# A change to a kernel

A Trainium2 kernel in raw Bass. Each change is traced through the code before it is run; then its result is given, and at the end why.

## The inputs

From the reference program:

~~~python
D_MODEL = 1024
BATCH = 1
SEQ = 512
DEPTH = 2
N_A = DEPTH // 2
N_B = DEPTH - N_A
POOL_WINDOWS = (2, 4, 8, 16)
N_POOL_GROUPS = len(POOL_WINDOWS)
GROUP_CH = D_MODEL // N_POOL_GROUPS
HEAD_DIM = 64
N_Q_HEADS = D_MODEL // HEAD_DIM
N_KV_HEADS = 4
Q_PER_KV = N_Q_HEADS // N_KV_HEADS
WINDOW = 128
BLOCK = 128
ROPE_THETA = 10000.0
ATTN_SCALE = 1.0 / math.sqrt(HEAD_DIM)
NEG_INF = -1e30
D_FF = 2816
CONV_WIDTH = 3
RMS_EPS = 1e-6
N_MIXERS = 2
N_A_LAYERS = (DEPTH + 1) // 2
N_B_LAYERS = DEPTH // 2
NORM_EPS = 1e-5
D_FF_2 = 4 * D_MODEL
N_MOD = 6
S5_WIDTH = D_MODEL
S5_GROUP = 16
S5_GROUPS = S5_WIDTH // S5_GROUP
S5_STATE = 64
S5_CHUNK = 128
S5_DT_MIN = 0.001
S5_DT_MAX = 0.1
M2_D_INNER = 2 * D_MODEL
M2_HEADDIM = 64
M2_HEADS = M2_D_INNER // M2_HEADDIM
M2_GROUPS = 4
M2_HPG = M2_HEADS // M2_GROUPS
M2_STATE = 128
M2_CONV = 4
M2_CHUNK = 128
M2_CONV_DIM = M2_D_INNER + 2 * M2_GROUPS * M2_STATE
M2_IN_DIM = M2_D_INNER + M2_CONV_DIM + M2_HEADS
M2_DT_MIN = 0.001
def setup_inputs(seed=0):
    out = dict(first_inputs(seed))
    for name, value in second_inputs(seed + 1).items():
        if name != "x":
            out[name + "_2"] = value
    return out
def setup_inputs(seed=0):
    import zlib
    import numpy as np
    out = dict(_drawn_inputs(seed))
    spreads = {}
    factors = {'ffn_conv_b': 3.481,
     'norm_mix_g_2': 5.718,
     'norm_mlp_g_2': 3.869,
     's5_lambda_re_2': 64.0,
     's5_lambda_im_2': 64.0,
     's5_log_dt_2': 64.0,
     's5_b_re_2': 64.0,
     's5_b_im_2': 64.0,
     's5_c_re_2': 64.0,
     's5_c_im_2': 64.0,
     's5_b_glu_2': 8.0,
     'm2_conv_b_2': 43.194,
     'm2_d_2': 52.16,
     'm2_norm_g_2': 25.917}
    for name, (base, spread) in spreads.items():
        noise = np.random.default_rng([zlib.crc32(name.encode()), seed]).standard_normal(out[name].shape)
        drawn = base * np.exp(spread * noise) if base else spread * noise
        out[name] = jnp.asarray(drawn.astype(out[name].dtype))
    for name, factor in factors.items():
        out[name] = (out[name] * factor).astype(out[name].dtype)
    return out
~~~

## The kernel

This version passes the check below. Parts that the changes do not touch are left out, as marked.

~~~python
from contextlib import ExitStack, contextmanager
import numpy as np
import concourse.bass as bass
from concourse import mybir
P = 128
T = 512
D = 1024
DC = D // P
FF = 2816
FC = FF // P
FH = FC // 2
MC = 4 * D // P
MH = MC // 2
DI = 2 * D
ZC = DI // P
XC = (DI + 2 * 4 * P) // P
NH2 = DI // 64
NB = T // P
# ... lines 19 to 21 left out
NEG = -1e30
# ... lines 23 to 49 left out
for _name, _cols in [
# ... lines 51 to 54 left out
    ("m2_conv_b", XC), ("m2_d", ZC), ("m2_norm", ZC), ("dt_bias", 1), ("a_log", 1), ("sinks", 16),
# ... lines 56 to 62 left out
TWO_PI_C = 2 * np.pi - TWO_PI_A - TWO_PI_B
MAGIC = 1.5 * 2 ** 23
UPPER = 2 * P + 64 + 4 * P
# ... lines 66 to 69 left out
    def after(self, k=1):
# ... lines 71 to 84 left out
def build(nc, weights, ada, vecs, consts, x_in, pos_in, s5_b, s5_c, out, stop=None):
    f32, f32r, i32 = mybir.dt.float32, mybir.dt.float32r, mybir.dt.int32
    ALU, ACT, AX = mybir.AluOpType, mybir.ActivationFunctionType, mybir.AxisListType
    ADD, SUB, MUL, MAX = ALU.add, ALU.subtract, ALU.mult, ALU.max
    at = [16512]
    def place(name, cols, dt=f32, offset=None):
        if offset is None:
            offset, at[0] = at[0], at[0] + (cols * 4 + 31) // 32 * 32
        return nc.alloc_sbuf_tensor_at(name, [P, cols], dt, offset=offset)
    KB = 1024
# ... lines 95 to 104 left out
    tg, tv, gl = place("tg", 2 * T), place("tv", 2 * T), place("gl", 2 * T)
    sq, sqsum, rstd = place("sq", 2 * T), place("sqsum", T), place("rstd", T)
# ... lines 107 to 109 left out
    ident, perm, ones = place("ident", P), place("perm", P), place("ones", P)
    at[0] = (at[0] + 31) // 32 * 32
    W0 = at[0]
    assert W0 + 5 * KB + 512 <= 229344, W0
    ada_w, ada_acc = place("ada_w", TILE, offset=A0 + 56 * KB), place("ada_acc", 2 * P, offset=W0 + 2 * KB)
    PW = 16 + T
    hp = place("pool_h", DC * PW, offset=A0)
    win = [place("pool_s0", 2 * PW, offset=H0), place("pool_s1", 2 * PW, offset=H0 + 5 * KB)]
    edge = place("pool_edge", 4 * 16, offset=H0 + 12 * KB)
    dd_hi, dd_lo = place("pool_d_hi", DC * T, f32r, offset=A0 + 20 * KB), place("pool_d_lo", DC * T, f32r, offset=A0 + 40 * KB)
    cosT, sinT = place("cos", T, offset=A0 + 16 * KB), place("sin", T, offset=A0 + 18 * KB)
    kdup = place("kdup", 4 * (P + T), offset=A0 + 20 * KB)
    posi = place("posi", T, i32, offset=W0 + 3 * KB)
    v_tok = place("v_tok", (NB + 1) * 256, offset=A0 + 48 * KB)
    s_sb = place("s_sb", 2 * 1024, offset=A0)
    p_t = place("p_t", 2 * 1024, offset=A0 + 8 * KB)
    masks = place("masks", 4 * P, offset=W0)
    mx = place("mx", 6 * 8, offset=W0 + 5 * KB)
    q = f
    cos5, sin5, turn5 = (place(n, 32 * P, offset=A0 + 16 * KB * k) for k, n in enumerate(("cos5", "sin5", "turn5")))
    b_raw, b_bar = place("b_raw", 2048, offset=A0 + 48 * KB), place("b_bar", 2048, offset=A0 + 56 * KB)
    b_tmp = turn5[:, 0:1024]
    b_t = b_raw
    c_mat = place("c_mat", 3072, offset=S0)
    small = place("small", 32 * 32, offset=W0)
    w5 = [[place(f"s5_w{u}{k}", T, offset=H0 + (4 * u + k) * 2 * KB) for k in range(4)] for u in range(2)]
    p5 = [[place(f"s5_p{u}{k}", T, offset=(H0 + (8 + 4 * u + k) * 2 * KB)) for k in range(4)] for u in range(2)]
    ub = sq
    bu5 = [place(f"s5_bu{u}", 2 * T, offset=A0 + (36 + 4 * u) * KB) for u in range(2)]
    g5 = [[place(f"s5_g{u}{k}", T, offset=A0 + (32 + 12 * u + 2 * k) * KB) for k in range(2)] for u in range(2)]
    zt, xbc = place("zt", ZC * T, offset=A0), place("xbc", XC * T, offset=A0 + 32 * KB)
    xdt, xdtd = place("xdt", NB * T, offset=H0), place("xdtd", NB * T, offset=H0 + 8 * KB)
    prev = place("prev", 3 * T, offset=H0 + 16 * KB)
# ... lines 143 to 150 stand in the diff
    acs_t, dt_t, decay, diag = (sq[:, k * P:(k + 1) * P] for k in range(4))
    ps = nc.psum_tensor("ps", [P, 8 * T], f32).__enter__()
    def bank(b, cols=T, p0=0, p1=P, off=0):
        return ps[p0:p1, b * T + off:b * T + off + cols]
    NORM, MOD = 4, 5
    def v(name, col=0, p=P):
        a, n = VECS[name]
        if isinstance(col, int):
            assert col < n
            return vec[0:p, a + col:a + col + 1]
        return vec[0:p, bass.ds(col + a, 1)]
# ... lines 162 to 164 left out
    def chunk(t, c, n=1):
        return t[:, c * T:(c + n) * T] if isinstance(c, int) else t[:, bass.ds(c * T, n * T)]
    def as3(ap, a):
        return ap.rearrange("p (a b) -> p a b", a=a)
    sems = {}
    def sem(name):
        if name not in sems:
            sems[name] = nc.semaphore(name).__enter__()
        return sems[name]
# ... lines 174 to 201 left out
    def _(sp):
# ... lines 203 to 205 left out
        sp.dma_start(edge[:, :], consts[:, 2 * P:2 * P + 64]).then_inc(sem("edge_landed"), 16)
# ... lines 207 to 212 left out
        for name, tiles, width, _ in phases:
# ... lines 214 to 223 left out
            if name == "pool":
                sp.dma_start(ident[:, :], consts[:, 0:P]).then_inc(sem("ident_landed"), 16)
                sp.dma_start(perm[:, :], consts[:, P:2 * P]).then_inc(sem("perm_landed"), 16)
                sp.dma_start(masks[:, :], consts[:, 2 * P + 64:UPPER]).then_inc(sem("masks_landed"), 16)
# ... lines 228 to 237 left out
    def _(pe):
# ... lines 239 to 288 left out
        def norm_sum_matmul():
# ... lines 290 to 293 left out
            nc.tensor.matmul(bank(NORM), ones[:, :], sqsum[:, :], start=True, stop=True).then_inc(norm_sum, 1)
# ... lines 295 to 305 left out
        def rope_pair():
            for s in range(2):
                pe.wait_ge(sem("qraw"), C["qraw"].after())
                nc.tensor.matmul(bank(6 + s), perm[:, :], chunk(tg, s), start=True, stop=True).then_inc(sem("rot"), 1)
# ... lines 310 to 312 left out
        for grp in range(4):
# ... lines 314 to 332 left out
        for k_ in ("act", "dve"):
            pe.wait_ge(acc_free[k_], freed[k_]["kproj"])
# ... lines 335 to 338 left out
        for n in range(NB):
# ... lines 340 to 348 left out
        pe.wait_ge(sem("ident_landed"), 16)
        pe.wait_ge(sem("rope_done"), 10)
        pe.wait_ge(sem("k_copied"), 2)
        UNITS = 4 * NB
        def scores(i):
# ... lines 354 to 356 left out
            for hh in range(4):
                h = 4 * gkv + hh
                p0, c0, k0 = 64 * (h % 2), (h // 2) * T + n * P, gkv * (P + T) + n * P
                last = nc.tensor.matmul(bank(hh % 2, 256, off=256 * (hh // 2)), q[p0:p0 + 64, c0:c0 + P],
                                        kdup[p0:p0 + 64, k0:k0 + 256], start=True, stop=True)
# ... lines 362 to 364 left out
        for i in range(UNITS):
# ... lines 366 to 370 left out
            for kb_ in range(2):
                for hh in range(4):
                    o = (i % 2) * 1024 + hh * 256 + kb_ * P
                    last = nc.tensor.transpose(bank(2 + kb_, P, off=hh * P), s_sb[:, o:o + P], ident[:, :])
# ... lines 375 to 381 left out
            for par in range(2):
                for kb_ in range(2):
                    o, v0 = (i % 2) * 1024 + kb_ * 512 + par * 256, (n + kb_) * 256 + gkv * 64
                    last = nc.tensor.matmul(as3(bank(6, 256, 64 * par, 64 * par + 64), 2), v_tok[:, v0:v0 + 64],
                                            as3(p_t[:, o:o + 256], 2), start=(kb_ == 0), stop=(kb_ == 1))
# ... lines 387 to 397 left out
        for half in range(2):
            pe.wait_ge(sem("b_bar_done"), half + 1)
            for j in range(DC):
                last = nc.tensor.transpose(bank(6 + j // 4, P, off=(j % 4) * P),
                                           b_bar[:, half * 1024 + j * P:half * 1024 + (j + 1) * P], ident[:, :])
            last.then_inc(sem("b_t_psum"), 1)
            pe.wait_ge(sem("b_t_done"), half + 1)
        for k_ in ("act", "dve"):
            pe.wait_ge(acc_free[k_], freed[k_]["s5_glu"])
        pe.wait_ge(sem("c_ready"), 1)
        S = {"bu": Count(1), "ub": Count(), "h": Count(), "y": Count(2)}
        def inputs5(j):
# ... lines 410 to 412 left out
            for i in range(4):
                rhs = ub[32 * i:32 * i + 32, j * P:(j + 1) * P]
                for half in range(2):
                    last = nc.tensor.matmul(bank(i, P, off=half * P),
# ... lines 417 to 437 left out
        with rounds(pe, NB - 1, *[(c, DC) for c in S.values()]):
# ... lines 439 to 455 left out
        for k_ in ("act", "dve"):
            pe.wait_ge(acc_free[k_], freed[k_]["m2_dt"])
        linear_tile("m2_dt", DC, 1, h_hi, h_lo, h_ready, 56)
        pe.wait_ge(sem("dt_copied"), 1)
        phase("m2_z", DC, 2, h_hi, h_lo, h_ready, 56)
        pe.wait_ge(sem("acs_done"), 1)
        for k_, row in enumerate((acs_row, dt_row)):
            for c in range(NB):
                last = nc.tensor.transpose(bank(6, 32, off=k_ * P + c * 32), row[0:32, c * P:(c + 1) * P], ident[0:32, 0:32])
# ... lines 465 to 470 stand in the diff
        pe.wait_ge(sem("cdec_done"), 1)
        for grp in range(4):
            Bf, Cf = 16 + grp, 20 + grp
            blk = lambda ch, c: xbc[:, ch * T + c * P:ch * T + (c + 1) * P]
            for c in range(NB):
                for q_ in range(4):
                    last = nc.tensor.transpose(bank(c, P, off=q_ * P), blk(4 * grp + q_, c), ident[:, :])
# ... lines 478 to 480 left out
            for c in range(NB - 1):
                last = nc.tensor.transpose(bank(4, P, off=c * P), blk(Bf, c), ident[:, :])
            last.then_inc(sem("bt_done"), 1)
            for c in range(NB):
                last = nc.tensor.matmul(bank(5, P, off=c * P), blk(Bf, c), blk(Cf, c), start=True, stop=True)
            last.then_inc(sem("cb_done"), 1)
            pe.wait_ge(sem("bt_copied"), grp + 1)
            for c in range(NB - 1):
                pe.wait_ge(sem("xdtd_done"), 3 * grp + c + 1)
                nc.tensor.matmul(bank((6, 7, 4)[c]), b_tok[:, c * P:(c + 1) * P], xdtd[:, c * T:(c + 1) * T],
# ... lines 491 to 507 stand in the diff
                        pe.wait_ge(sem("y_summed"), pair - 1)
                    for c in range(1, NB):
# ... lines 510 to 525 stand in the diff
                pe.wait_ge(sem("gsq_done"), 4 * grp + q_ + 1)
                last = nc.tensor.matmul(bank(4), ones[:, :], chunk(ea, q_ % 2), start=(q_ == 0), stop=(q_ == 3))
                last.then_inc(sem("gsum_done"), 1)
        phase("m2_out", ZC, 1, a_hi, a_lo, sem("y_split"), 0)
        norm_sum_matmul()
        if stop == "x7":
            return
        mlp(1)
    @block.scalar
    def _(act):
# ... lines 536 to 538 left out
        def split_hi():
# ... lines 540 to 545 left out
            nc.scalar.activation(w_hi[:, u * TILE:(u + 1) * TILE], raw[:, u * TILE:(u + 1) * TILE],
                                 ACT.Copy).then_inc(w_hi_done, 1)
# ... lines 548 to 577 left out
        def split_norm(dst, shift=None):
            for c in range(DC):
                act.wait_ge(hf_done, C["hf"].after())
                b = 0.0 if shift is None else shift(c)
                nc.scalar.activation(chunk(dst, c), chunk(tg, c % 2), ACT.Identity, bias=b).then_inc(h_hi_done, 1)
# ... lines 583 to 591 left out
        for c in range(DC):
            act.wait_ge(sem("pool_df"), c + 1)
            nc.scalar.activation(chunk(dd_hi, c), chunk(f, c), ACT.Copy).then_inc(sem("pool_dhi"), 1)
        norm_start()
        for grp in range(4):
# ... lines 597 to 599 left out
            for m in range(2):
                ins = nc.scalar.activation(chunk(f, 2 * grp + m), bank(2 * (grp % 2) + m), ACT.Identity,
                                           scale=v("pool_scale", 2 * grp + m))
            ins.then_inc(pool_out, 1)
# ... lines 604 to 611 left out
        def ffn(layer):
            wcol, bcol = 3 * 2 * FC * layer, 2 * FC * layer
            hidden = Count()
            def conv_glu(u):
                j = hidden.now()
                for m, t in ((0, tg), (1, tv)):
# ... lines 618 to 622 left out
                nc.scalar.activation(chunk(gl, u), chunk(tg, u), ACT.Gelu_apprx_tanh).then_inc(gelu_done, 1)
                act.wait_ge(prod_done, C["prod"].after())
                nc.scalar.activation(chunk(a_hi, slot.now()), chunk(gl, u), ACT.Copy).then_inc(a_hi_done, 1)
# ... lines 626 to 628 left out
            def copy_out(u):
                nc.scalar.activation(chunk(f, out_chunk.now()), bank(2 * u), ACT.Copy).then_inc(acc_free["act"], 1)
# ... lines 631 to 658 left out
        def copy_raw(u):
            for m in range(2):
                act.wait_ge(rope_done, C["qraw"].now())
                nc.scalar.activation(chunk(tg, m), bank(2 * u + m), ACT.Copy).then_inc(qraw, 1)
# ... lines 663 to 666 left out
        for m in range(2):
            nc.scalar.activation(chunk(tg, m), bank(2 * (g.n % 2) + m), ACT.Copy).then_inc(qraw, 1)
        for m in range(2):
            act.wait_ge(rope_done, m + 1)
            for half in range(2):
                dst0 = (2 * m + half) * (P + T) + P
                for to in range(2):
                    ins = nc.scalar.activation(kdup[64 * to:64 * to + 64, dst0:dst0 + T],
                                               sq[64 * half:64 * half + 64, m * T:(m + 1) * T], ACT.Copy)
            ins.then_inc(sem("k_copied"), 1)
# ... lines 677 to 679 left out
        for n in range(NB):
            ins = nc.scalar.activation(v_tok[:, (n + 1) * 256:(n + 2) * 256], bank(n, 256), ACT.Copy)
        ins.then_inc(sem("v_copied"), 1)
# ... lines 683 to 685 left out
        def exps(i):
            b = (i % 2) * 24
            act.wait_ge(sem("nm_ready"), i + 1)
            for hh in range(4):
                o = (i % 2) * 1024 + hh * 256
                nc.scalar.activation(s_sb[:, o:o + 256], s_sb[:, o:o + 256], ACT.Exp,
                                     bias=mx[:, b + 4 + hh:b + 5 + hh], accum_out=mx[:, b + 12 + hh:b + 13 + hh])
            nc.scalar.activation(mx[:, b + 16:b + 20], mx[:, b + 8:b + 12], ACT.Exp).then_inc(sem("exp_done"), 1)
        exps(0)
        for i in range(4 * NB):
# ... lines 696 to 699 left out
            nc.scalar.activation(p_t[:, (i % 2) * 1024:(i % 2) * 1024 + 512], bank(2), ACT.Copy).then_inc(sem("pt_a"), 1)
            if i + 1 < 4 * NB:
                exps(i + 1)
            act.wait_ge(sem("o_done"), i + 1)
            nc.scalar.activation(as3(h_hi[:, :], DC)[:, 2 * gkv:2 * gkv + 2, n * P:(n + 1) * P],
                                 as3(bank(6, 256), 2), ACT.Copy).then_inc(sem("o_hi"), 1)
        o_chunk = Count()
        def copy_f(u):
            for m in range(2):
                square(bank(2 * u + m), m)
            for m in range(2):
                ins = nc.scalar.activation(chunk(f, o_chunk.now() + m), bank(2 * u + m), ACT.Copy)
            ins.then_inc(acc_free["act"], 1)
# ... lines 713 to 727 left out
        def copy_u(u):
            for m in range(2):
                ins = nc.scalar.activation(chunk(f, u_chunk.now() + m), bank(2 * u + m), ACT.Copy)
            ins.then_inc(acc_free["act"], 1)
            u_chunk.after(2)
        u_chunk = Count()
        nc.scalar.activation(sv(0), vs("log_dt", 0, 32), ACT.Exp).then_inc(sem("s5_dt"), 1)
        act.wait_ge(sem("s5_angles"), 1)
        nc.scalar.activation(sv(6), sv(1), ACT.Exp)
# ... lines 737 to 743 left out
        for half in range(2):
            act.wait_ge(sem("b_t_psum"), half + 1)
            nc.scalar.activation(b_t[:, half * 1024:(half + 1) * 1024], ps[:, 6 * T:8 * T], ACT.Copy).then_inc(sem("b_t_done"), 1)
        S = {"done": Count(), "used": Count(2)}
        act.wait_ge(sem("turns_used"), 1)
        nc.scalar.activation(as3(ub[:, :], DC), as3(f[:, :], DC)[:, :, 0:P], ACT.Copy).then_inc(sem("ub_ready"), DC)
        def block5(b):
            for j in range(DC):
# ... lines 752 to 754 left out
                nc.scalar.activation(as3(bu5[j % 2][:, :], 4), as3(ps[:, 0:4 * T], 4)[:, :, 0:2 * P],
                                     ACT.Copy).then_inc(sem("bu_copied"), 1)
                if b is not None:
                    nc.scalar.activation(ub[:, j * P:(j + 1) * P], f[:, bass.ds(b * P + (j * T + P), P)],
                                         ACT.Copy).then_inc(sem("ub_ready"), 1)
        with rounds(act, NB - 1, *[(c, DC) for c in S.values()]) as b:
            block5(b)
        block5(None)
        act.wait_ge(sem("y5_read"), NB * DC + 2)
        for c in range(DC):
# ... lines 765 to 768 left out
            nc.scalar.activation(chunk(h_hi, c), chunk(gl, c % 2), ACT.Copy).then_inc(h_hi_done, 1)
        oc, xw = Count(), Count(freed["dve"]["s5_glu"])
        def glu(u):
            j = oc.now()
            nc.scalar.activation(chunk(tg, u), bank(2 * u), ACT.Identity, bias=v("b_glu", j)).then_inc(sem("glu_pre"), 1)
# ... lines 774 to 783 left out
        def mlp(layer):
            ar = Count(4 * FH + 2 * MH * layer)
            rsq = Count(2 * MH * layer)
            def relu(u):
                act.wait_ge(a_ready, ar.now(2))
                nc.scalar.activation(chunk(tg, u), bank(2 * u), ACT.Relu)
                nc.scalar.activation(chunk(tv, u), bank(2 * u + 1), ACT.Relu).then_inc(acc_free["act"], 1)
                for t in (tg, tv):
                    act.wait_ge(sem("relu_sq"), rsq.after())
                    nc.scalar.activation(chunk(a_hi, hc.now()), chunk(t, u), ACT.Copy).then_inc(a_hi_done, 1)
# ... lines 794 to 819 left out
        nc.scalar.activation(tg[0:32, 0:T], bank(2 * (g.n % 2), T, 0, 32), ACT.Identity, bias=v("dt_bias", 0, 32)).then_inc(sem("dt_copied"), 1)
        nc.scalar.activation(small32, v("a_log", 0, 32), ACT.Exp).then_inc(sem("a_exp"), 1)
        g.after()
        act.wait_ge(sem("dt_abs"), 1)
        nc.scalar.activation(tg[0:32, T:2 * T], gl[0:32, 0:T], ACT.Exp, scale=-1.0).then_inc(sem("dt_exp"), 1)
        act.wait_ge(sem("dt_onep"), 1)
        nc.scalar.activation(tv[0:32, 0:T], tv[0:32, T:2 * T], ACT.Ln).then_inc(sem("dt_ln"), 1)
        zc = Count()
        def silu_z(u):
            nc.scalar.activation(chunk(zt, zc.now()), bank(2 * u), ACT.Silu).then_inc(sem("xbc_done"), 1)
            nc.scalar.activation(chunk(zt, zc.now() + 1), bank(2 * u + 1), ACT.Silu).then_inc(acc_free["act"], 1)
# ... lines 831 to 837 stand in the diff
        nc.scalar.activation(decay, decay, ACT.Exp)
        nc.scalar.activation(cdec[:, :], bank(7, P), ACT.Exp, scale=float(D)).then_inc(sem("cdec_done"), 1)
        xc, xd, fd, gc = Count(), Count(ZC // 2), Count(freed["dve"]["m2_xbc"]), Count(2 * FH * 2)
        def conv_silu(u):
            act.wait_ge(sem("xbc_done"), xd.now(2))
            for m, t in ((0, tg), (1, tv)):
                nc.scalar.activation(chunk(t, u), bank(2 * u + m), ACT.Identity, scale=v("m2_conv_w", xc.now() + (3 * XC + m)),
                                     bias=v("m2_conv_b", xc.now() + m)).then_inc(conv_pre, 1)
            split_hi()
            act.wait_ge(gate_conv, gc.after())
            nc.scalar.activation(chunk(xbc, xc.now()), chunk(tg, u), ACT.Silu).then_inc(sem("xbc_done"), 1)
            act.wait_ge(acc_free["dve"], fd.after())
            nc.scalar.activation(chunk(xbc, xc.now() + 1), chunk(tv, u), ACT.Silu).then_inc(sem("xbc_done"), 1)
            xc.after(2)
            xd.after(2)
        tiles("m2_xbc", conv_silu, (xc, 2), (xd, 2), (fd, 1), (gc, 1), splits=True)
# ... lines 854 to 868 stand in the diff
                    act.wait_ge(sem("y_summed"), 4 * (grp + 1))
                else:
                    act.wait_ge(sem("gsum_done"), 4 * grp + q_ - 1)
                nc.scalar.activation(chunk(ea, q_ % 2), chunk(yg, q_), ACT.Square).then_inc(sem("gsq_done"), 1)
            act.wait_ge(sem("gsum_done"), 4 * (grp + 1))
            nc.scalar.activation(rstd[:, :], bank(4), ACT.Sqrt, bias=EPS_B, scale=D / 512.0).then_inc(sem("gstd_done"), 1)
            for q_ in range(4):
                act.wait_ge(sem("y_normed"), 4 * grp + q_ + 1)
                nc.scalar.activation(chunk(a_hi, 4 * grp + q_), chunk(yg, q_), ACT.Copy).then_inc(sem("y_hi"), 1)
# ... lines 878 to 890 left out
    def _(dve):
        g, split = Count(), Count()
        C = {k: Count() for k in ("norm", "step", "hi", "lo", "conv", "a_hi", "x", "qraw", "ada", "landed")}
        def mark(ins):
            ins.then_inc(dve_step, 1)
            return C["step"].after()
        def split_lo():
# ... lines 898 to 901 left out
            o = slice(u * TILE, (u + 1) * TILE)
            nc.vector.tensor_tensor(w_lo[:, o], raw[:, o], w_hi[:, o].bitcast(f32), SUB).then_inc(w_split, 1)
        def ada_product():
            dve.wait_ge(ada_landed, C["landed"].after(16))
            dve.wait_ge(ada_used, C["ada"].after())
            for i in range(2 * DC):
                k, o = i // 2, slice(i % 2 * P, i % 2 * P + P)
                w, c = ada_w[:, k * 2 * P + i % 2 * P:k * 2 * P + i % 2 * P + P], cond[:, k:k + 1]
                if k == 0:
                    ins = nc.vector.tensor_scalar(ada_acc[:, o], w, c, None, MUL)
                else:
                    dve.wait_ge(dve_step, C["step"].now(1))
                    ins = nc.vector.scalar_tensor_tensor(ada_acc[:, o], w, c, ada_acc[:, o], MUL, ADD)
                if i < 2 * DC - 1:
                    mark(ins)
            ins.then_inc(ada_summed, 1)
# ... lines 918 to 940 left out
        def norm_x(gains, dst_hi, dst_lo, shift=None):
            def lo(c):
                dve.wait_ge(h_hi_done, C["hi"].after())
                C["lo"].after()
                args = (chunk(dst_lo, c), chunk(tg, c % 2))
                if shift is None:
                    ins = nc.vector.tensor_tensor(*args, chunk(dst_hi, c).bitcast(f32), SUB)
                else:
                    ins = nc.vector.scalar_tensor_tensor(*args, shift(c), chunk(dst_hi, c).bitcast(f32), ADD, SUB)
                ins.then_inc(h_ready, 1)
            for c in range(DC):
                dve.wait_ge(h_ready, C["lo"].now())
                nc.vector.scalar_tensor_tensor(chunk(tg, c % 2), chunk(x, c), gains(c), rstd[:, :],
# ... lines 954 to 970 left out
        hp3 = as3(hp[:, :], DC)
# ... lines 972 to 975 left out
        w3 = [as3(w[:, :], 2) for w in win]
        def pool_lo(grp):
            for c in (2 * grp, 2 * grp + 1):
                dve.wait_ge(sem("pool_dhi"), c + 1)
                nc.vector.tensor_tensor(chunk(dd_lo, c), chunk(f, c), chunk(dd_hi, c).bitcast(f32), SUB).then_inc(pool_d, 1)
        for grp in range(4):
# ... lines 982 to 991 left out
            e = edge[:, grp * 16:(grp + 1) * 16].rearrange("p (o a) -> p o a", o=1).broadcast_to([P, 2, 16])
            last = mark(nc.vector.tensor_tensor(src[:, :, 16:32], src[:, :, 16:32], e, MUL))
            dve.wait_ge(dve_step, last)
            for k in range(2):
                nc.vector.scalar_tensor_tensor(chunk(f, 2 * grp + k), src[:, k, 16:], 1.0 / w, hp3[:, 2 * grp + k, 16:],
                                               MUL, SUB).then_inc(sem("pool_df"), 1)
# ... lines 998 to 1010 left out
        def ffn(layer):
            wcol = 3 * 2 * FC * layer
            hidden = Count()
            def conv_glu(u):
                j = hidden.now()
                for s in (1, 2):
                    for m, t in ((0, tg), (1, tv)):
# ... lines 1018 to 1021 left out
                        ins = nc.vector.scalar_tensor_tensor(
                            t[:, u * T + s:(u + 1) * T], ps[:, (2 * u + m) * T:(2 * u + m) * T + T - s],
                            v("conv_w", j + (wcol + (2 - s) * 2 * FC + m * FC)), t[:, u * T + s:(u + 1) * T], MUL, ADD)
                        if s == 1:
                            mark(ins)
                        else:
                            ins.then_inc(gate_conv if m == 0 else acc_free["dve"], 1)
                split_lo()
                dve.wait_ge(a_hi_done, C["a_hi"].after())
                nc.vector.tensor_tensor(chunk(a_lo, slot.now()), chunk(gl, u), chunk(a_hi, slot.now()).bitcast(f32),
                                        SUB).then_inc(a_ready, 1)
# ... lines 1033 to 1057 left out
        def chain(ins):
            dve.wait_ge(dve_step, mark(ins))
# ... lines 1060 to 1087 left out
        def soften(i):
# ... lines 1089 to 1094 left out
            nc.vector.scalar_tensor_tensor(sb4, as3(ps[:, 0:1024], 4), 0.125, mask4, MUL, ADD).then_inc(sem("s_read"), 1)
# ... lines 1096 to 1109 left out
        def output_lo(i):
# ... lines 1111 to 1113 left out
            nc.vector.tensor_tensor(as3(h_lo[:, :], DC)[dst], as3(bank(6, 256), 2), as3(h_hi[:, :], DC)[dst].bitcast(f32),
                                    SUB).then_inc(sem("o_split"), 1)
# ... lines 1116 to 1171 left out
        TS(12, sv(6), 1.0, 3e38, SUB, ALU.min)
        TT(13, sv(1), sv(4), ALU.is_equal)
        TT(11, sv(11), sv(12), SUB)
# ... lines 1175 to 1192 left out
        TT(16, sv(16), sv(17), SUB)
        TT(16, sv(16), sv(14), MUL)
        dve.wait_ge(sem("b_landed"), 16)
        wide = lambda k: sv(k).rearrange("p (a o) -> p a o", o=1).broadcast_to([P, 32, 32])
        t3 = lambda ap: as3(ap, 32)
        br, bi_ = t3(b_raw[:, 0:1024]), t3(b_raw[:, 1024:2048])
        for half, (x_, y_, op) in enumerate(((br, bi_, SUB), (bi_, br, ADD))):
# ... lines 1200 to 1204 left out
        tok = vs("tok", 0, P).rearrange("p (o t) -> p o t", o=1).broadcast_to([P, 32, P])
        phi = sv(10).rearrange("p (a o) -> p a o", o=1).broadcast_to([P, 32, P])
        chain(nc.vector.tensor_tensor(as3(turn5[:, :], 32), tok, phi, MUL))
        chain(nc.vector.tensor_scalar(cos5[:, :], turn5[:, :], MAGIC, MAGIC, ADD, SUB))
        nc.vector.tensor_tensor(turn5[:, :], turn5[:, :], cos5[:, :], SUB).then_inc(sem("turns_done"), 1)
# ... lines 1210 to 1214 left out
        S = {"bu": Count(1), "v": Count(), "scan": Count(1), "carry": Count(2), "y": Count(2)}
        cs = lambda t, j: as3(t[:, j * T:(j + 1) * T], 4)
        def rotate_in(j):
            w = [as3(t[:, :], 4) for t in w5[j % 2]]
            b4 = as3(bu5[j % 2][:, :], 4)
# ... lines 1220 to 1225 left out
        def scan(j):
            dve.wait_ge(sem("carry"), S["carry"].now(1))
            S["carry"].after()
            for half in range(2):
                dve.wait_ge(sem("v_ready"), S["v"].after())
                for i in range(4):
                    s_ = 4 * j + i
                    ins = nc.vector.tensor_tensor_scan(
                        g5[j % 2][half][:, i * P:(i + 1) * P], sv(6)[:, s_:s_ + 1].broadcast_to([P, P]),
                        w5[j % 2][2 * half][:, i * P:(i + 1) * P], sv(18 + half)[:, s_:s_ + 1], MUL, ADD)
            ins.then_inc(sem("scanned"), 1)
# ... lines 1237 to 1257 left out
        with rounds(dve, NB - 1, *[(c, DC * (2 if k == "v" else 1)) for k, c in S.items()]) as b:
            block5(b, True)
        block5(NB - 1, False)
        dve.wait_ge(sem("carry"), 2 + DC * NB)
        for c in range(DC):
            dve.wait_ge(h_hi_done, C["hi"].after())
            C["lo"].after()
            nc.vector.tensor_tensor(chunk(h_lo, c), chunk(gl, c % 2), chunk(h_hi, c).bitcast(f32), SUB).then_inc(h_ready, 1)
        oc, gp_ = Count(), Count()
        def glu(u):
            dve.wait_ge(sem("glu_pre"), gp_.after(2))
            chain(nc.vector.tensor_tensor(chunk(tg, u), chunk(tg, u), chunk(tv, u), MUL))
            xx = chunk(x, oc.now())
            nc.vector.scalar_tensor_tensor(xx, chunk(tg, u), mod[:, bass.ds(oc.now() + 16, 1)], xx, MUL, ADD).then_inc(acc_free["dve"], 1)
# ... lines 1272 to 1277 left out
        def mlp(layer):
            fa = Count(freed["act"][f"mlp{layer}_in_a"])
            def squared(u):
                dve.wait_ge(acc_free["act"], fa.after())
                for t in (tg, tv):
                    nc.vector.tensor_tensor(chunk(t, u), chunk(t, u), chunk(t, u), MUL).then_inc(sem("relu_sq"), 1)
                for t in (tg, tv):
                    dve.wait_ge(a_hi_done, C["a_hi"].after())
                    nc.vector.tensor_tensor(chunk(a_lo, hc.now()), chunk(t, u), chunk(a_hi, hc.now()).bitcast(f32), SUB).then_inc(a_ready, 1)
# ... lines 1287 to 1304 left out
        r32 = slice(0, 32)
        V, E_, L, W_, Ab = tg[r32, 0:T], tg[r32, T:2 * T], tv[r32, 0:T], tv[r32, T:2 * T], gl[r32, 0:T]
# ... lines 1307 to 1314 left out
        chain(nc.vector.tensor_scalar(W_, W_, 1.0, None, SUB))
# ... lines 1316 to 1320 left out
        chain(nc.vector.tensor_tensor(L, L, W_, MUL))
        chain(nc.vector.scalar_tensor_tensor(dt_row[r32, :], V, 0.0, L, MAX, ADD))
        dve.wait_ge(sem("a_exp"), 1)
        chain(nc.vector.tensor_scalar(Ab, dt_row[r32, :], small32, -1.0, MUL, MUL))
        for c in range(NB):
            o = slice(c * P, (c + 1) * P)
            chain(nc.vector.tensor_tensor_scan(acs_row[r32, o], one_col[r32, :].broadcast_to([32, P]), Ab[:, o], 0.0, MUL, ADD))
        for c in range(NB):
# ... lines 1329 to 1334 stand in the diff
        xc = Count()
        def conv4(u):
            for s in (1, 2, 3):
                for m, t in ((0, tg), (1, tv)):
                    if s == 1:
                        dve.wait_ge(conv_pre, C["conv"].after())
                    else:
                        dve.wait_ge(dve_step, C["step"].now(0 if s == 3 and m else 1))
                    ins = nc.vector.scalar_tensor_tensor(
                        t[:, u * T + s:(u + 1) * T], ps[:, (2 * u + m) * T:(2 * u + m) * T + T - s],
                        v("m2_conv_w", xc.now() + ((3 - s) * XC + m)), t[:, u * T + s:(u + 1) * T], MUL, ADD)
                    if s < 3:
                        mark(ins)
                    else:
                        ins.then_inc(gate_conv if m == 0 else acc_free["dve"], 1)
            split_lo()
# ... lines 1351 to 1365 stand in the diff
                if c == 0:
                    nc.vector.tensor_copy(dst, bank(6)).then_inc(sem("prev_done"), 1)
                else:
                    dve.wait_ge(sem("prev_done"), 3 * grp + c)
                    h8 = cdec[:, c * 32 + 8 * grp:c * 32 + 8 * grp + 8].rearrange("p (a o) -> p a o", o=1).broadcast_to([P, 8, 64])
                    chain(nc.vector.tensor_tensor(as3(ytmp[:, :], 8), as3(prev[:, (c - 1) * T:c * T], 8), h8, MUL))
                    nc.vector.tensor_tensor(dst, ytmp[:, :], bank((6, 7, 4)[c]), ADD).then_inc(sem("prev_done"), 1)
# ... lines 1373 to 1401 stand in the diff
                n = 4 * grp + q_
                nc.vector.scalar_tensor_tensor(chunk(yg, q_), chunk(yg, q_), v("m2_norm", n), rstd[:, :], MUL, MUL).then_inc(sem("y_normed"), 1)
            for q_ in range(4):
                n = 4 * grp + q_
                dve.wait_ge(sem("y_hi"), n + 1)
                nc.vector.tensor_tensor(chunk(a_lo, n), chunk(yg, q_), chunk(a_hi, n).bitcast(f32), SUB).then_inc(sem("y_split"), 1)
        oc = Count()
# ... lines 1409 to 1423 left out
    def _(gp):
# ... lines 1425 to 1427 left out
        def norm_adds(loads=0):
# ... lines 1429 to 1431 left out
            gp.memset(sqsum[:, :], 0.0).then_inc(sq_added, 1)
            for c in range(DC):
                gp.wait_ge(sq_ready, DC * n + c + 1)
                gp.wait_ge(sq_added, 9 * n + c + 1)
                gp.tensor_tensor(sqsum[:, :], sqsum[:, :], chunk(sq, c % 2), ADD).then_inc(sq_added, 1)
# ... lines 1437 to 1446 left out
        gp.memset(as3(hp[:, :], DC)[:, :, 0:16], 0.0)
        gp.memset(as3(win[0][:, :], 2)[:, :, 0:16], 0.0)
        gp.memset(as3(win[1][:, :], 2)[:, :, 0:16], 0.0).then_inc(sem("pads_zero"), 1)
# ... lines 1450 to 1481 left out
        kd3 = as3(kdup[:, :], 4)
# ... lines 1483 to 1512 left out
        S = {"in": Count(), "used": Count(2), "scan": Count(1), "dve": Count(), "y": Count(2), "gp": Count()}
        def add_inputs(j):
# ... lines 1515 to 1518 left out
            gp.tensor_tensor(w[2][:, :], w[2][:, :], w[3][:, :], SUB).then_inc(sem("v_ready"), 1)
        def rotate_out(j):
# ... lines 1521 to 1528 left out
            for half, op in enumerate((SUB, ADD)):
                ends = [as3(pp[2 * half + k][:, :], 4)[:, :, P - 1:P] for k in range(2)]
                dst = small[:, (18 + half) * 32 + 4 * j:(18 + half) * 32 + 4 * j + 4].rearrange("p (a o) -> p a o", o=1)
                ins = gp.tensor_tensor(dst, *ends, op)
            ins.then_inc(sem("carry"), 1)
# ... lines 1534 to 1538 left out
        add_inputs(0)
        with rounds(gp, NB - 1, *[(c, DC) for c in S.values()]):
            block5(True)
        block5(False)
        norm_adds()
        if stop == "x5":
            return
        norm_adds()
# ... lines 1547 to 1571 stand in the diff
        norm_adds()
    block.__exit__(None, None, None)
def _col_blocks(w, rows, cols):
    w = w.reshape(w.shape[0] // P, P, w.shape[1] // P, P)
    return w[rows][:, :, cols].transpose(1, 2, 0, 3).reshape(P, -1)
def pack_weights(i):
    w = np.zeros((NT, P, TILE), np.float32)
    at = [0]
# ... lines 1580 to 1610 left out
    dt_cols = np.zeros((D, P), np.float32)
# ... lines 1612 to 1619 left out
def pack_vecs(i):
    o = np.zeros((P, NV), np.float32)
# ... lines 1622 to 1624 left out
    feat = lambda a: np.asarray(a, np.float32).reshape(-1, P).T
# ... lines 1626 to 1633 left out
    put("log_dt", feat(np.repeat(i["s5_log_dt_2"][0], 64)))
    put("m2_d", feat(np.repeat(i["m2_d_2"][0], 64)))
    put("dt_bias", i["m2_dt_bias_2"][0][:, None])
    put("a_log", i["m2_a_log_2"][0][:, None])
    put("sinks", np.broadcast_to(i["sinks"][0].reshape(4, 2, 2).transpose(0, 2, 1).reshape(1, 16), (P, 16)))
    freq = 1.0 / (np.float32(10000.0) ** (np.arange(0, 64, 2, dtype=np.float32) / np.float32(64)))
    put("inv_freq", np.tile(freq.astype(np.float32), 4)[:, None])
    put("rope_sign", np.where(np.arange(P) % 64 < 32, -1.0, 1.0)[:, None])
    put("tok", np.broadcast_to(np.arange(1, P + 1, dtype=np.float32)[None], (P, P)))
    return o
def shape_constants():
    p = np.arange(P)
    swap = np.zeros((P, P), np.float32)
    swap[(p // 64) * 64 + (p + 32) % 64, p] = 1.0
    edge = np.ones((4, 16), np.float32)
    for g, w in enumerate((2, 4, 8, 16)):
        edge[g] = w / np.minimum(np.arange(1, 17), w)
    qi, kj = p[:, None], np.arange(256)[None]
# ... lines 1652 to 1658 stand in the diff
    i = {k: np.asarray(a) for k, a in inputs.items()}
    f = lambda a: np.ascontiguousarray(a, dtype=a.dtype)
    ada = i["ada_w_2"].reshape(2, DC, P, ADA // 2, 2, P).transpose(0, 3, 2, 1, 4, 5).reshape(ADA_TILES * P, TILE)
    b = np.zeros((2, 2, 64, 32, 32), np.float32)
    c = np.zeros((2, 2, 64, 32, 32), np.float32)
    for n, part in enumerate(("re", "im")):
        bb = i[f"s5_b_{part}_2"][0].reshape(32, 2, 64, 16)
        cc = i[f"s5_c_{part}_2"][0].transpose(0, 2, 1).reshape(32, 2, 64, 16)
# ... lines 1667 to 1669 left out
    lay = lambda a: np.ascontiguousarray(a.reshape(2, P, 1024).transpose(1, 0, 2).reshape(P, 2048))
    return {
        "weights": pack_weights(i), "ada": f(ada), "vecs": pack_vecs(i), "consts": shape_constants(),
        "x_in": f(i["x"][0].T.reshape(DC, P, T).transpose(1, 0, 2).reshape(P, DC * T)),
        "pos_in": f(np.broadcast_to(i["positions"][0][None], (P, T)).astype(np.int32)),
        "s5_b": lay(b), "s5_c": lay(c),
    }
def kernel(**inputs):
# ... lines 1678 to 1680 left out
    ins = arrays(inputs)
    aps = {k: nc.dram_tensor(f"{k}_dram", a.shape, mybir.dt.from_np(a.dtype), kind="ExternalInput").ap()
           for k, a in ins.items()}
    out = nc.dram_tensor("out_dram", (P, DC * T), mybir.dt.float32, kind="ExternalOutput").ap()
    build(nc, **aps, out=out)
    r = run_bass_kernel_spmd(nc, [{f"{k}_dram": a for k, a in ins.items()}], core_ids=[0])
    y = r.results[0]["out_dram"]
    return np.ascontiguousarray(y.reshape(P, DC, T).transpose(2, 1, 0).reshape(1, T, D))
~~~

## The check

Each version is built for the chip and then run in the instruction-level simulator with its race detector on. The run must end, and the outputs must be finite and agree with the reference within bounds. A version can fail by a data race, a semaphore race, a deadlock, NaN or inf, wrong values, a read of memory that it has not written, or a refusal by the build. The simulator fills memory that was never written with NaN and refuses most reads of bytes that still belong to an earlier tile. The race detector takes semaphore waits and drains, with what follows from them, as order. Queue order serves between TensorE's matmuls and transposes, except in the row-tile case below; on another engine it does not order a compute instruction's write after an earlier compute instruction's read, whatever the distance. It also counts as data races, when nothing orders them, two engines on one PSUM bank and 32-partition quadrant, reads included; two matmuls from different row tiles of one tiling mode into one bank and quadrant; and two Pool instructions in which different Q7 cores both read or both write the same 16 partitions, the cores being counted from each operand's start partition. A wait on an engine's compute instruction covers its earlier compute instructions. Most reads of SBUF or PSUM bytes last written under another tensor's name are refused, padding included.

## Change 1, to the kernel above

~~~diff
--- before.py
+++ after.py
@@ -143,8 +143,11 @@
     b_tok, cbm = place("b_tok", T, offset=H0 + 22 * KB), place("cbm", T, offset=H0 + 24 * KB)
     ea, ytmp = place("ea", 2 * T, offset=H0 + 26 * KB), place("ytmp", T, offset=H0 + 30 * KB)
     yg = place("yg", 4 * T, offset=S0 + 4 * KB)
-    acs_row, ea_row = place("acs_row", T, offset=W0), place("ea_row", T, offset=W0 + 2 * KB)
-    cdec, upper = place("cdec", P, offset=W0 + 4 * KB), place("upper", P, offset=W0 + 4 * KB + 512)
+    acs_row, acs_hi = place("acs_row", T, offset=W0), place("acs_hi", T, f32r, offset=W0 + 2 * KB)
+    acs_lo = place("acs_lo", T, f32r, offset=W0)
+    ident_r = place("ident_r", 32, f32r, offset=W0 + 5 * KB + 64)
+    cdec, causal = place("cdec", P, offset=W0 + 4 * KB), place("causal", P, offset=W0 + 4 * KB + 512)
+    lmat = [tg[:, 0:T], tg[:, T:2 * T], sqsum[:, :]]
     one_col = place("one_col", 1, offset=W0 + 5 * KB)
     small32 = place("a_exp_col", 1, offset=W0 + 5 * KB + 32)[0:32, :]
     dt_row = place("dt_row", T, offset=S0 + 10 * KB)
@@ -465,6 +468,7 @@
         last.then_inc(sem("rows_t"), 1)
         nc.tensor.matmul(bank(7, P), ones[0:32, :], diag[0:32, :], start=True, stop=True).then_inc(sem("alast_done"), 1)
         phase("m2_xbc", DC, 2, h_hi, h_lo, h_ready, 56)
+        pe.wait_ge(sem("acs_split"), 1)
         for k_ in ("act", "dve"):
             pe.wait_ge(acc_free[k_], freed[k_]["m2_out"])
         pe.wait_ge(sem("xbc_done"), ZC // 2 + XC)
@@ -491,17 +495,18 @@
                                  start=True, stop=True).then_inc(sem("st_done"), 1)
             pe.wait_ge(sem("xdt_done"), NB * (grp + 1))
             pe.wait_ge(sem("prev_done"), 3 * (grp + 1))
-            pe.wait_ge(sem("cb_masked"), grp + 1)
+            pe.wait_ge(sem("cb_copied"), grp + 1)
             def spread(hh):
                 n = 8 * grp + hh
                 if hh >= 2:
                     pe.wait_ge(sem("diff_done"), n - 1)
-                nc.tensor.matmul(bank(hh % 2), ident[0:32, n:n + 1].broadcast_to([32, P]), acs_row[0:32, :],
-                                 start=True, stop=True).then_inc(sem("bc_done"), 1)
+                    pe.wait_ge(sem("ea_done"), n - 1)
+                pick = ident_r[0:32, n:n + 1].broadcast_to([32, P])
+                nc.tensor.matmul(bank(hh % 2), pick, acs_hi[0:32, :], start=True, stop=False)
+                nc.tensor.matmul(bank(hh % 2), pick, acs_lo[0:32, :], start=False, stop=True).then_inc(sem("bc_done"), 1)
             spread(0)
+            spread(1)
             for hh in range(8):
-                if hh < 7:
-                    spread(hh + 1)
                 n, pair, q_ = 8 * grp + hh, 4 * grp + hh // 2, hh // 2
                 if hh % 2 == 0:
                     if q_ >= 2:
@@ -510,16 +515,14 @@
                         last = nc.tensor.matmul(bank(4 + q_ % 2, P, off=c * P), prev[:, (c - 1) * T + q_ * P:(c - 1) * T + (q_ + 1) * P],
                                                 blk(Cf, c), start=True, stop=True)
                     last.then_inc(sem("off_done"), 1)
-                    for k_ in range(2):
-                        last = nc.tensor.matmul(bank(6 + q_ % 2, T, 64 * k_, 64 * k_ + 64), ident[0:32, n + k_:n + k_ + 1].broadcast_to([32, 64]),
-                                                ea_row[0:32, :], start=True, stop=True)
-                    last.then_inc(sem("ea_done"), 1)
+                if hh < 6:
+                    spread(hh + 2)
                 pe.wait_ge(sem("m_ready"), n + 1)
                 p0 = 64 * (hh % 2)
                 for c in range(NB):
                     last = nc.tensor.matmul(bank(2 + q_ % 2, P, p0, p0 + 64, off=c * P),
                                             xdt[:, c * T + hh * 64:c * T + (hh + 1) * 64],
-                                            tg[:, (hh % 2) * T + c * P:(hh % 2) * T + (c + 1) * P], start=True, stop=True)
+                                            lmat[n % 3][:, c * P:(c + 1) * P], start=True, stop=True)
                 last.then_inc(sem("yd_done"), 1)
             pe.wait_ge(sem("y_summed"), 4 * (grp + 1))
             for q_ in range(4):
@@ -831,7 +834,9 @@
             zc.after(2)
         tiles("m2_z", silu_z, (zc, 2))
         act.wait_ge(sem("acs_done"), 1)
-        nc.scalar.activation(ea_row[0:32, :], acs_row[0:32, :], ACT.Exp)
+        act.wait_ge(sem("ident_landed"), 16)
+        nc.scalar.activation(ident_r[0:32, :], ident[0:32, 0:32], ACT.Copy)
+        nc.scalar.activation(acs_hi[0:32, :], acs_row[0:32, :], ACT.Copy).then_inc(sem("acs_hi_done"), 1)
         act.wait_ge(sem("rows_t"), 1)
         nc.scalar.activation(sq[:, 0:256], bank(6, 256), ACT.Copy).then_inc(sem("rows_copied"), 1)
         act.wait_ge(sem("decay_arg"), 1)
@@ -854,15 +859,21 @@
         for grp in range(4):
             act.wait_ge(sem("bt_done"), grp + 1)
             nc.scalar.activation(b_tok[:, 0:384], bank(4, 384), ACT.Copy).then_inc(sem("bt_copied"), 1)
+            act.wait_ge(sem("cb_done"), grp + 1)
+            if grp:
+                act.wait_ge(sem("m_ready"), 8 * grp)
+                act.wait_ge(sem("gsum_done"), 4 * grp)
+            nc.scalar.activation(cbm[:, :], bank(5), ACT.Copy).then_inc(sem("cb_copied"), 1)
             for hh in range(8):
-                n, pair = 8 * grp + hh, 4 * grp + hh // 2
-                if hh % 2 == 0:
-                    act.wait_ge(sem("ea_done"), pair + 1)
-                    if grp and hh == 0:
-                        act.wait_ge(sem("gsum_done"), 4 * grp)
-                    nc.scalar.activation(chunk(ea, (hh // 2) % 2), bank(6 + (hh // 2) % 2), ACT.Copy).then_inc(sem("ea_copied"), 1)
-                act.wait_ge(sem("min_done"), n + 1)
-                nc.scalar.activation(chunk(tg, hh % 2), chunk(tg, hh % 2), ACT.Exp).then_inc(sem("exp2_done"), 1)
+                n, pair, q_ = 8 * grp + hh, 4 * grp + hh // 2, hh // 2
+                p0 = 64 * (hh % 2)
+                act.wait_ge(sem("bc_done"), n + 1)
+                if q_ >= 2 and hh % 2 == 0:
+                    act.wait_ge(sem("y_summed"), pair - 1)
+                nc.scalar.activation(ea[p0:p0 + 64, (q_ % 2) * T:(q_ % 2 + 1) * T], bank(hh % 2, T, p0, p0 + 64),
+                                     ACT.Exp).then_inc(sem("ea_done"), 1)
+                act.wait_ge(sem("diff_done"), n + 1)
+                nc.scalar.activation(lmat[n % 3], lmat[n % 3], ACT.Exp).then_inc(sem("exp2_done"), 1)
             for q_ in range(4):
                 act.wait_ge(sem("gated"), 4 * grp + q_ + 1)
                 if q_ < 2:
@@ -1329,6 +1340,9 @@
             ins = nc.vector.tensor_scalar(diag[r32, c * 32:(c + 1) * 32], ident[r32, 0:32], acs_row[r32, (c + 1) * P - 1:(c + 1) * P], None, MUL)
         ins.then_inc(sem("acs_done"), 1)
         tiles("m2_z", nothing)
+        dve.wait_ge(sem("acs_hi_done"), 1)
+        dve.wait_ge(sem("rows_t"), 1)
+        nc.vector.tensor_tensor(acs_lo[r32, :], acs_row[r32, :], acs_hi[r32, :].bitcast(f32), SUB).then_inc(sem("acs_split"), 1)
         dve.wait_ge(sem("rows_copied"), 1)
         dve.wait_ge(sem("alast_done"), 1)
         nc.vector.scalar_tensor_tensor(decay, bank(7, P), float(D), acs_t, MUL, SUB).then_inc(sem("decay_arg"), 1)
@@ -1351,15 +1365,16 @@
             xc.after(2)
         tiles("m2_xbc", conv4, (xc, 2), (C["conv"], 2), (C["step"], 4), splits=True)
         dve.wait_ge(sem("cdec_done"), 1)
-        dve.wait_ge(sem("upper_landed"), 16)
+        dve.wait_ge(sem("causal_landed"), 16)
         for grp in range(4):
             for c in range(NB):
                 dve.wait_ge(sem("xt_done"), 4 * grp + c + 1)
                 d8 = dt_t[:, c * 32 + 8 * grp:c * 32 + 8 * grp + 8].rearrange("p (a o) -> p a o", o=1).broadcast_to([P, 8, 64])
                 nc.vector.tensor_tensor(as3(xdt[:, c * T:(c + 1) * T], 8), as3(bank(c), 8), d8, MUL).then_inc(sem("xdt_done"), 1)
-            dve.wait_ge(sem("cb_done"), grp + 1)
-            up = upper[:, :].rearrange("p (o k) -> p o k", o=1).broadcast_to([P, NB, P])
-            nc.vector.tensor_tensor(as3(cbm[:, :], NB), as3(bank(5), NB), up, MUL).then_inc(sem("cb_masked"), 1)
+            for c in range(NB - 1):
+                dve.wait_ge(sem("xdt_done"), 4 * grp + c + 1)
+                d8 = decay[:, c * 32 + 8 * grp:c * 32 + 8 * grp + 8].rearrange("p (a o) -> p a o", o=1).broadcast_to([P, 8, 64])
+                nc.vector.tensor_tensor(as3(xdtd[:, c * T:(c + 1) * T], 8), as3(xdt[:, c * T:(c + 1) * T], 8), d8, MUL).then_inc(sem("xdtd_done"), 1)
             for c in range(NB - 1):
                 dve.wait_ge(sem("st_done"), 3 * grp + c + 1)
                 dst = prev[:, c * T:(c + 1) * T]
@@ -1373,29 +1388,37 @@
             def differ(hh):
                 n = 8 * grp + hh
                 dve.wait_ge(sem("bc_done"), n + 1)
-                if n >= 2:
-                    dve.wait_ge(sem("yd_done"), n - 1)
-                a_s = as3(acs_t, NB)[:, :, n:n + 1].broadcast_to([P, NB, P])
-                nc.vector.tensor_tensor(as3(chunk(tg, hh % 2), NB), as3(bank(hh % 2), NB), a_s, SUB).then_inc(sem("diff_done"), 1)
+                if n >= 3:
+                    dve.wait_ge(sem("yd_done"), n - 2)
+                for c in range(NB):
+                    o = slice(c * P, (c + 1) * P)
+                    ins = nc.vector.scalar_tensor_tensor(lmat[n % 3][:, o], bank(hh % 2, P, off=c * P), acs_t[:, c * 32 + n:c * 32 + n + 1],
+                                                         causal[:, :], SUB, ALU.min)
+                ins.then_inc(sem("diff_done"), 1)
+            def sum_y(q_):
+                pair = 4 * grp + q_
+                dve.wait_ge(sem("off_done"), pair + 1)
+                dve.wait_ge(sem("ea_done"), 2 * pair + 2)
+                chain(nc.vector.tensor_tensor(ytmp[:, P:], bank(4 + q_ % 2, T - P, off=P), ea[:, (q_ % 2) * T + P:(q_ % 2 + 1) * T], MUL))
+                dve.wait_ge(sem("yd_done"), 2 * pair + 2)
+                if grp:
+                    dve.wait_ge(sem("y_split"), 4 * (grp - 1) + q_ + 1)
+                chain(nc.vector.scalar_tensor_tensor(chunk(yg, q_), chunk(xbc, pair), v("m2_d", pair), bank(2 + q_ % 2), MUL, ADD))
+                yy = yg[:, q_ * T + P:(q_ + 1) * T]
+                nc.vector.tensor_tensor(yy, yy, ytmp[:, P:], ADD).then_inc(sem("y_summed"), 1)
+                dve.wait_ge(sem("y_summed"), pair + 1)
             differ(0)
+            differ(1)
+            dve.wait_ge(sem("cb_copied"), grp + 1)
             for hh in range(8):
-                n, q_ = 8 * grp + hh, hh // 2
-                pair = 4 * grp + q_
-                if hh < 7:
-                    differ(hh + 1)
+                n = 8 * grp + hh
                 dve.wait_ge(sem("exp2_done"), n + 1)
-                nc.vector.tensor_tensor(chunk(tg, hh % 2), chunk(tg, hh % 2), cbm[:, :], MUL).then_inc(sem("m_ready"), 1)
-                if hh % 2:
-                    dve.wait_ge(sem("off_done"), pair + 1)
-                    dve.wait_ge(sem("ea_copied"), pair + 1)
-                    chain(nc.vector.tensor_tensor(ytmp[:, P:], bank(4 + q_ % 2, T - P, off=P), ea[:, (q_ % 2) * T + P:(q_ % 2 + 1) * T], MUL))
-                    dve.wait_ge(sem("yd_done"), n + 1)
-                    if grp:
-                        dve.wait_ge(sem("y_split"), 4 * (grp - 1) + q_ + 1)
-                    chain(nc.vector.scalar_tensor_tensor(chunk(yg, q_), chunk(xbc, pair), v("m2_d", pair), bank(2 + q_ % 2), MUL, ADD))
-                    yy = yg[:, q_ * T + P:(q_ + 1) * T]
-                    nc.vector.tensor_tensor(yy, yy, ytmp[:, P:], ADD).then_inc(sem("y_summed"), 1)
-                    dve.wait_ge(sem("y_summed"), pair + 1)
+                nc.vector.tensor_tensor(lmat[n % 3], lmat[n % 3], cbm[:, :], MUL).then_inc(sem("m_ready"), 1)
+                if hh < 6:
+                    differ(hh + 2)
+                if hh % 2 == 0 and hh:
+                    sum_y(hh // 2 - 1)
+            sum_y(3)
             dve.wait_ge(sem("gstd_done"), grp + 1)
             chain(nc.vector.reciprocal(rstd[:, :], rstd[:, :]))
             for q_ in range(4):
@@ -1547,25 +1570,14 @@
         if stop == "x6":
             return
         gp.wait_ge(h_ready, 64)
-        gp.dma_start(upper[:, :], consts[:, UPPER:UPPER + P]).then_inc(sem("upper_landed"), 16)
-        gp.wait_ge(sem("upper_landed"), 16)
-        gp.wait_ge(sem("cdec_done"), 1)
+        gp.dma_start(causal[:, :], consts[:, UPPER:UPPER + P]).then_inc(sem("causal_landed"), 16)
         def gate(grp, q_):
             n = 4 * grp + q_
             gp.wait_ge(sem("y_summed"), n + 1)
             gp.tensor_tensor(chunk(yg, q_), chunk(yg, q_), chunk(zt, n), MUL).then_inc(sem("gated"), 1)
         for grp in range(4):
-            for c in range(NB - 1):
-                gp.wait_ge(sem("xdt_done"), 4 * grp + c + 1)
-                d8 = decay[:, c * 32 + 8 * grp:c * 32 + 8 * grp + 8].rearrange("p (a o) -> p a o", o=1).broadcast_to([P, 8, 64])
-                gp.tensor_tensor(as3(xdtd[:, c * T:(c + 1) * T], 8), as3(xdt[:, c * T:(c + 1) * T], 8), d8, MUL).then_inc(sem("xdtd_done"), 1)
-            for hh in range(8):
-                n, q_ = 8 * grp + hh, hh // 2
-                gp.wait_ge(sem("diff_done"), n + 1)
-                gp.tensor_scalar(chunk(tg, hh % 2), chunk(tg, hh % 2), 0.0, None, ALU.min).then_inc(sem("min_done"), 1)
-                if hh % 2 == 0 and hh:
-                    gate(grp, q_ - 1)
-            gate(grp, 3)
+            for q_ in range(4):
+                gate(grp, q_)
         norm_adds()
         if stop == "x7":
             return
@@ -1652,7 +1664,7 @@
     rel = P + qi - kj
     valid = (rel >= 0) & (rel < P)
     masks = [np.where(valid & (n * P + kj - P >= 0), 0.0, NEG) for n in (0, 1)]
-    upper = (p[None] >= p[:, None]).astype(np.float32)
+    upper = np.where(p[None] >= p[:, None], 0.0, NEG)
     return np.concatenate([np.eye(P), swap, np.broadcast_to(edge.reshape(1, -1), (P, 64))] + masks + [upper],
                           axis=1).astype(np.float32)
 def arrays(inputs):
~~~

### Trace

Step 1. The hunks, in order.
- Placement: `ea_row` and `upper` go. `acs_hi` (f32r, W0+2K), `acs_lo` (f32r, W0, over `acs_row`), `ident_r` (W0+5K+64) and `causal` come in. `lmat` is three buffers: the two halves of `tg`, and `sqsum`.
- PE: a new wait on `acs_split`; `cb_copied` replaces `cb_masked`. `spread` becomes two f32r matmuls into bank `hh % 2`, runs two heads ahead, and gains a wait on `ea_done`. The `ea_row` matmuls into banks 6 and 7 go. The yd matmuls read `lmat[n % 3]`.
- ACT: writes `ident_r` and `acs_hi`, copies bank 5 to `cbm`, and takes Exp from bank `hh % 2` into half of `ea`, then Exp on `lmat`.
- DVE: writes `acs_lo`, takes over `xdtd`, makes `differ` a fused subtract and min with `causal`, and moves the summing into `sum_y`.
- Pool: loads `causal`, keeps only the gates, and loses `xdtd` and the min.
- Host: `upper` becomes 0 or NEG.

Step 2. Placement. `ident_r` takes 32*4 = 128 bytes, W0+5K+64 to W0+5K+192. `one_col` and `small32` end at +36, and the assert allows 5 KB + 512, so it fits. `mx` covers those bytes only during attention. `acs_hi` takes exactly the 2 KB that `ea_row` had.

Step 3. Is `acs_row` read after `acs_lo` has replaced its bytes? The readers are the PE transposes, the ACT copy and the DVE's own `diag`. The DVE waits `acs_hi_done` 1 and `rows_t` 1 before the in-place subtract, which settles the first two; `diag` is earlier on the DVE and `acs_done` follows it, and ACT and PE wait `acs_done` before those two increments, so the same waits settle it too. PE reads `acs_lo` only after `acs_split`. The read is under the new name, which was the last written. The write spans the same 32 rows that the matmul reads.

Step 4. Are the f32r operands sound in value? `acs_hi` is a rounded Copy, `acs_lo` is the remainder, and `ident_r` holds 0 and 1. The two products add up to nearly full fp32. `start=True, stop=False` then `start=False, stop=True` into one bank is an ordinary group. The stationary operand is a step-0 broadcast to 128 columns, as it was in f32; the Trainium skill does not say that f32r forbids it.

Step 5. `ident_r` written by ACT: it waits `ident_landed` 16, and the PE's `acs_split` wait follows `acs_hi_done`, which comes after the `ident_r` copy on ACT. Ordered.

Step 6. `lmat` rotation. `differ` at n=3 writes slot 0 and waits `yd_done` 1, so head 0 was consumed. At n=17 it writes slot 2 and waits 15, so head 14 was consumed. At n=31, slot 1 waits 29, covering head 28. For `sqsum`, Pool's next `norm_adds` memset follows `gate(3, 3)`, which waits `y_summed` 16. `sum_y(3)` waits `yd_done` 32 before that. The third buffer is free by then.

Step 7. Deadlock, group 0. PE does spread 0 and 1, then the off matmuls, then `spread(2)`, which needs `diff_done` 1 and `ea_done` 1. ACT gives ea 0, then after `diff_done` 1 gives exp 0. The DVE has done differ 0 and 1, waits `cb_copied` 1, then makes `m_ready` 1, and `differ(2)` waits `bc_done` 3.
In a middle trip, ACT at hh=4 waits `y_summed` 1. The DVE produces it in `sum_y(0)` at its hh=2, after `differ(4)`, which needs `bc_done` 5. PE issues `spread(4)` at hh=2, after `m_ready` 2. That needs `diff_done` 3 and `ea_done` 3, neither of which waits on `y_summed`.
At the end, ACT at hh=6 waits `y_summed` 2 from the DVE's hh=4, which needs exp 4; that is earlier on ACT. No cycle appears.

Step 8. PSUM bank `hh % 2`. Who touches it at n=0? PE writes it and increments `bc_done` to 1. ACT then runs:
`act.wait_ge(sem("bc_done"), n + 1)` and `nc.scalar.activation(ea[p0:p0 + 64, ...], bank(hh % 2, T, p0, p0 + 64), ACT.Exp)`.
The DVE runs:
`dve.wait_ge(sem("bc_done"), n + 1)` and four `scalar_tensor_tensor` reading `bank(hh % 2, P, off=c * P)` on all 128 partitions.
Does anything order these two reads of bank 0, quadrants 0 and 1? ACT waits `diff_done` n+1 only after its bank read, before the `lmat` Exp. The DVE waits `ea_done` only in `sum_y`. Before `differ(0)` the DVE has no wait on `ea_done`, and its `cb_copied` wait comes after `differ(1)`. ACT's earlier `cb_copied` precedes `spread(0)`, so it says nothing about the Exp that follows.

Step 9. Could a later trip be ordered? At n=5 the DVE waits `bc_done` 6 and `yd_done` 3; ACT waits `bc_done` 6 after exp 4, which needs `diff_done` 5. Neither names the other's read of head 5. At n=4 ACT waits `y_summed` 1, which the DVE issues in `sum_y(0)` after `differ(4)`, so that trip happens to be ordered. The same holds for n=6, by `sum_y(1)` after `differ(6)`. Heads 0 to 3, 5 and 7 stay unordered.
The PSUM page of the Trainium skill says that a bank does not arbitrate: two engines in one bank and quadrant at once collide, two reads included. The old code had only the DVE reading banks 0 and 1 here; its `ea` went through banks 6 and 7.

Step 10. PE's reuse of the bank is guarded: `spread(2)` waits both `diff_done` 1 and `ea_done` 1. The next group's transposes into banks 0 to 3 follow PE's wait on `y_summed` 4(grp+1), whose `sum_y(3)` waited `ea_done` 8(grp+1). The gap is therefore only between the two readers.

Step 11. The rest. `cbm` is overwritten after `m_ready` 8*grp. Bank 5 is rewritten by the off matmuls after `cb_copied`. `ea` at a group start waits `gsum_done` 4*grp. The DVE's `xdtd` reads `decay` after `cdec_done`, and last group's PE reads of `xdtd` are covered by the `st_done` waits. `causal` is waited by the DVE, and min with 0 or -1e30 before Exp gives finite values. In the fused instruction only one tensor input is in PSUM, which is legal.

Step 12. Weighing. One fault stands: ACT's Exp and the DVE's subtract both start from `bc_done` and read the same bank and quadrants with no order between them, first at head 0 of group 0. No wait closes it on any schedule, and the check counts reads by two engines as a race. Build, deadlock and values raise nothing ahead of it. The forecast is a data race on PSUM bank 0.

Verdict before the run: it fails with a data race (chance of passing: 4 in 100).

### Result

The version failed with a data race.

~~~text
PsumBankConflict: PSUM bank conflict (core 0): Activation READ(ps) and the earlier DVE READ(ps) both use PSUM bank 0, partitions 0-31, and nothing orders them: the earlier instruction is DVE instruction #2319 and engine Activation is only synchronized with DVE instructions through #2315.
Prior Instruction I-12236 : DVE TensorScalarPtr out=[dt.float32@tg_58_set+384:[[1024, 128], [1, 128]]] in=[dt.float32@ps_set+384:[[4096, 128], [1, 128]], dt.float32@sq_61_set+96:[[1024, 128], [1, 1]], dt.float32@causal_132_set:[[128, 128], [1, 128]]] op0=AluOpType.subtract reverse0=False op1=AluOpType.min reverse1=False apply_transpose=False is_tensor_scalar_addr=False is_scalar_tensor_tensor=True is_tensor_tensor_scan=False negate_second_output=False  update:S[diff_done]++1
Current Instruction I-8192 : ACT Activation wait:S[bc_done]>=1 out=[dt.float32@ea_124_set:[[1024, 64], [1, 512]]] in=[dt.float32@ps_set:[[4096, 64], [1, 512]], 0, 1, 0] func=ActivationFunctionType.Exp  update:S[ea_done]++1
~~~

## Trying a fix

Step 8 found this fault. The message's prior instruction is the DVE's last `differ(0)` piece, which increments `diff_done`; the current one is the Exp into `ea`, waiting only `bc_done` 1. Both read bank 0, partitions 0-31. Activation must wait `diff_done` n+1 before reading the bank.

~~~diff
--- before.py
+++ after.py
@@ -869,9 +869,9 @@
                 p0 = 64 * (hh % 2)
                 act.wait_ge(sem("bc_done"), n + 1)
+                act.wait_ge(sem("diff_done"), n + 1)
                 if q_ >= 2 and hh % 2 == 0:
                     act.wait_ge(sem("y_summed"), pair - 1)
                 nc.scalar.activation(ea[p0:p0 + 64, (q_ % 2) * T:(q_ % 2 + 1) * T], bank(hh % 2, T, p0, p0 + 64),
                                      ACT.Exp).then_inc(sem("ea_done"), 1)
-                act.wait_ge(sem("diff_done"), n + 1)
                 nc.scalar.activation(lmat[n % 3], lmat[n % 3], ACT.Exp).then_inc(sem("exp2_done"), 1)
             for q_ in range(4):
~~~

For every head the Exp of the bank now follows all four DVE reads, and PE's `ea_done` wait still holds back the next write. The new risk is a cycle: `differ(n)` needs `bc_done` n+1, hence at most `ea_done` n-1, two heads back, so none forms. `sum_y` asks only for heads whose `differ` is already issued. What remains is a fault that the early stop hid, in the reuse of `lmat`, `cbm` or bank 4. Chance of passing: 87 in 100.

The patched version passed the check.

The pass confirms the cause in the simulator's check; the patched version was not run on a chip. The patch moves the `diff_done` wait ahead of the bank's read, and so cures the fault by a true order of the two reads. It gives up their overlap, which the rule forbids. The mirrored wait, on `ea_done` in `differ`, would deadlock at head 4: ACT waits `y_summed` 1 there, and `sum_y(0)` follows `differ(4)`. The try's bound of `ea_done` n-1 holds for the third and later heads of a group, and for the second. The first head of a later group lies behind `ea_done` n: PE has waited `y_summed` 4*grp, and the last `sum_y(3)` waited `ea_done` 8*grp. That still asks only for earlier heads, so no cycle forms.

## Why change 1 failed

The deciding rule is the stated check's: two engines on one bank and quadrant need an order, reads included. Before the change only the DVE read these banks here; `ea` came through banks 6 and 7.

A chip would be harmed when the reads overlap: the PSUM page of the Trainium skill measured such reads by ScalarE and VectorE raising `PSUM_COLLISION`, the readers mostly getting wrong data.

The trace in hindsight. The forecast was right, by the right cause. Steps 8 and 9 decided it, and they hold.

Step 2's words on `mx` rest on left-out lines. The patched version keeps the f32r pair of matmuls with its broadcast `pick` and the three-slot `lmat`, so the doubt of step 4 is settled for the check, and step 6's account of the slots stands. It keeps step 7's order of the two Exps on ACT but puts a `diff_done` wait before the first, so its pass shows that the stricter order does not deadlock.

To carry over. When a change gives a PSUM bank a second reader on another engine, check that one reader waits, directly or through other waits, for the other's completion: a shared wait on the producing matmul does not order two reads of the same bank and quadrant.
